# RWKV, pooling and differential-attention mixer, cross-attention and gated feed-forward block

A Trainium2 kernel in Tile, and a series of changes to it. Each change is traced through the code, then its result is given.

The kernel keeps most activations feature-major in SBUF and streams 128 weight units through `_Weights`. Each unit is loaded by DMA, then split by ScalarE and VectorE into a high and a low F32R part, and `mm3` sums three matmuls per product. `funit` reads a unit as four row blocks of 256 columns and leaves features on partitions, while `tgroup` reads it as two row blocks of 512 columns and leaves tokens on partitions. Eight PSUM banks are shared by the tags `acc` and `aux`, four each, and SBUF is divided between a pool of constants, `cp`, and a pool of tagged slots, `sb`. Semaphores generated from the tile accesses order the engines, and a slot is reused once the last access to its earlier tile is done.

## The inputs

The reference program's inputs, by name, type and shape:

~~~text
x: float32 [1, 512, 1024]
mem: float32 [1, 256, 1024]
mix_norm_g: float32 [1, 1024]
w_in: float32 [1, 1024, 2816]
pool_w: float32 [1, 4, 64, 64]
pool_scale: float32 [1, 256]
rwkv_mu: float32 [1, 1024]
rwkv_w0: float32 [1, 256]
rwkv_w2: float32 [1, 64, 256]
rwkv_a0: float32 [1, 256]
rwkv_a2: float32 [1, 64, 256]
rwkv_g2: float32 [1, 128, 256]
rwkv_k_k: float32 [1, 256]
rwkv_k_a: float32 [1, 256]
rwkv_r_k: float32 [1, 4, 64]
rwkv_ln_w: float32 [1, 256]
rwkv_ln_b: float32 [1, 256]
diff_q_norm: float32 [1, 2, 64]
diff_k_norm: float32 [1, 2, 64]
diff_lq1: float32 [1, 64]
diff_lk1: float32 [1, 64]
diff_lq2: float32 [1, 64]
diff_lk2: float32 [1, 64]
diff_subln: float32 [1, 128]
w_out: float32 [1, 1024, 1024]
xa_norm_g: float32 [1, 1024]
mem_norm_g: float32 [1, 1024]
xa_wq: float32 [1, 1024, 1024]
xa_wk: float32 [1, 1024, 1024]
xa_wv: float32 [1, 1024, 1024]
xa_wo: float32 [1, 1024, 1024]
xa_q_norm: float32 [1, 256]
xa_k_norm: float32 [1, 256]
ffn_norm_g: float32 [1, 1024]
ffn_w_up: float32 [1, 1024, 5632]
ffn_conv_w: float32 [1, 3, 2816]
ffn_conv_b: float32 [1, 2816]
ffn_w_down: float32 [1, 2816, 1024]
~~~

## The kernel

This version passes the check below.

~~~python
import math
from contextlib import ExitStack
import numpy as np
import concourse.bass as bass
import concourse.tile as tile
from concourse import mybir
from concourse._compat import with_exitstack
F32 = mybir.dt.float32
F32R = mybir.dt.float32r
AF = mybir.ActivationFunctionType
ALU = mybir.AluOpType
AX = mybir.AxisListType
P = 128
S = 512
D = 1024
NK = D // P
M = 256
H = 4
C = 64
NC = S // C
FF = 2816
NF = FF // P
EPS = 1e-6
GN_EPS = 64e-5
CDEC = math.exp(-0.5)
LAMBDA_INIT = 0.8 - 0.6 * math.exp(0.0)
NEG = -1e30
_PCOLS = [("mix_norm_g", 8), ("xa_norm_g", 8), ("mem_norm_g", 8), ("ffn_norm_g", 8),
          ("rwkv_mu", 8), ("rwkv_w0", 2), ("rwkv_a0", 2), ("rwkv_k_k", 2), ("rwkv_k_a", 2),
          ("rwkv_r_k", 2), ("rwkv_ln_w", 2), ("rwkv_ln_b", 2), ("pool_scale", 2),
          ("diff_q_norm", 1), ("diff_k_norm", 1), ("diff_subln", 1), ("xa_q_norm", 2),
          ("xa_k_norm", 2), ("ffn_conv_w", 66), ("ffn_conv_b", 22)]
PC, _o = {}, 0
for _n, _w in _PCOLS:
    PC[_n] = _o
    _o += _w
NPC = _o
MC = {"pool_w": 0, "wa2": 256, "g2": 512, "lqk": 768}
NMC = 768 + 256
CC = {"ident": 0, "mask": 128, "bones": 256, "ones": 384, "cnt": 512, "invw": 544}
NCC = 546
KO = (0, 1, 4, 5, 6, 7, 2, 3)
def _consts():
    p = np.arange(P)
    c = np.zeros((P, NCC), np.float32)
    c[:, 0:128] = np.eye(P)
    j, t = (p % 64)[:, None], np.arange(64)[None, :]
    c[:, 128:192] = j <= t
    c[:, 192:256] = j < t
    same = (p[:, None] // 64) == (p[None, :] // 64)
    c[:, 256:384] = same
    c[:, 384:512] = 1.0
    w = np.array([[2, 8], [4, 16]], np.float32)[p // 64]
    c[:, 512:544] = (1.0 / np.minimum(np.arange(16)[None, None, :] + 1, w[:, :, None])).reshape(P, 32)
    c[:, 544:546] = 1.0 / w
    kl = np.arange(S)[None, :] - 384
    slopes = 2.0 ** (-8.0 * (np.arange(H) + 1) / H)
    b = np.stack([-(sl * np.abs(p[:, None] - kl)) for sl in slopes], 1)
    hidden = (kl >= 64) & (p[:, None] < 64)
    b = np.where(hidden[:, None, :], NEG, b).astype(np.float32)
    return c, np.ascontiguousarray(b)
def _pack(inputs):
    I = {k: np.asarray(v) for k, v in inputs.items()}
    f = {k: v[0] for k, v in I.items()}
    cols = []
    for n, w in _PCOLS:
        cols.append(f[n].reshape(w, P).T)
    pvec = np.concatenate(cols, 1)
    z64 = np.zeros((64, 64), np.float32)
    pw = f["pool_w"]
    pool = [np.block([[pw[2 * i], z64], [z64, pw[2 * i + 1]]]) for i in range(2)]
    wa2 = np.concatenate([f["rwkv_w2"], f["rwkv_a2"]], 0)
    lqk = np.concatenate([f["diff_lq1"], f["diff_lk1"], f["diff_lq2"], f["diff_lk2"]])
    pmat = np.concatenate(pool + [wa2, f["rwkv_g2"], np.tile(lqk[None], (P, 1))], 1)
    def fgroup(w, c0, ko):
        g = w[:, c0:c0 + 256].reshape(-1, P, 256)[list(ko)].transpose(1, 0, 2)
        return [g[:, 0:4].reshape(P, 1024), g[:, 4:8].reshape(P, 1024)]
    def tgroup(w, c0):
        g = w[:, c0:c0 + 512].reshape(-1, P, 512).transpose(1, 0, 2)
        return [g[:, 2 * i:2 * i + 2].reshape(P, 1024) for i in range(g.shape[1] // 2)]
    def fpair(w, c0, c1, ko):
        a, b = fgroup(w, c0, ko), fgroup(w, c1, ko)
        return [a[0], b[0], a[1], b[1]]
    std = tuple(range(8))
    u = []
    wi = f["w_in"]
    for c0 in (1024, 256, 512, 768):
        u += fgroup(wi, c0, std)
    for c0 in (1280, 1792, 2304):
        u += tgroup(wi, c0)
    u += fgroup(wi, 0, std)
    for h in range(4):
        u += fgroup(f["xa_wk"], h * 256, std)
    for c0 in (0, 512):
        u += tgroup(f["xa_wv"], c0)
    for w, ko in ((f["w_out"], KO), (f["xa_wq"], std), (f["xa_wo"], std)):
        u += fpair(w, 0, 256, ko) + fpair(w, 512, 768, ko)
    for g in range(11):
        u += fpair(f["ffn_w_up"], g * 256, FF + g * 256, std)
    wd = f["ffn_w_down"].reshape(NF, P, D).transpose(1, 0, 2)
    for gp in range(2):
        for q in range(5):
            for g in range(2):
                c0 = gp * 512 + g * 256
                u.append(wd[:, 4 * q:4 * q + 4, c0:c0 + 256].reshape(P, 1024))
        e = wd[:, 20:22, gp * 512:gp * 512 + 512].reshape(P, 2, 2, 256).transpose(0, 2, 1, 3)
        u.append(e.reshape(P, 1024))
    wpack = np.stack(u, 0)
    cst, bias = _consts()
    return {
        "xt": np.ascontiguousarray(I["x"][0].T),
        "memt": np.ascontiguousarray(I["mem"][0].T),
        "wp": np.ascontiguousarray(wpack),
        "pvec": np.ascontiguousarray(pvec),
        "pmat": np.ascontiguousarray(pmat),
        "cst": cst,
        "bias": bias,
    }
class _Weights:
    def __init__(self, tc, pool, wp, ahead, nraw, nsplit):
        self.tc, self.nc, self.pool, self.wp = tc, tc.nc, pool, wp
        self.ahead, self.nraw, self.nsplit = ahead, nraw, nsplit
        self.n = wp.shape[0]
        self.next = 0
        self.got = {}
    def ensure(self, upto):
        nc = self.nc
        while self.next <= min(upto, self.n - 1):
            i = self.next
            with self.tc.high_priority():
                raw = self.pool.tile([P, 1024], F32, name=f"wr{i}", tag="wraw", bufs=self.nraw)
                nc.sync.dma_start(raw, self.wp[i])
                hi = self.pool.tile([P, 1024], F32R, name=f"wh{i}", tag="whi", bufs=self.nsplit)
                lo = self.pool.tile([P, 1024], F32R, name=f"wl{i}", tag="wlo", bufs=self.nsplit)
                nc.scalar.activation(hi, raw, AF.Copy)
                nc.vector.tensor_tensor(lo, raw, hi.bitcast(F32), ALU.subtract)
            self.got[i] = (hi, lo)
            self.next += 1
    def get(self, i):
        self.ensure(i + self.ahead)
        return self.got.pop(i)
@with_exitstack
def trunk_body(ctx: ExitStack, tc: tile.TileContext, A, dbg=None, stop=None):
    nc = tc.nc
    xt, memt, outT = A["xt"], A["memt"], A["out"]
    cp = ctx.enter_context(tc.tile_pool(name="cp", bufs=1))
    sb = ctx.enter_context(tc.tile_pool(name="sb", bufs=1))
    pp = ctx.enter_context(tc.tile_pool(name="pp", bufs=1, space=bass.MemoryType.PSUM))
    cnt = [0]
    def slot(tag, bufs, shape=(P, 512), dt=F32, nm=None):
        cnt[0] += 1
        return sb.tile(list(shape), dt, name=f"{nm or tag}_{cnt[0]}", tag=tag, bufs=bufs)
    def xs(dt=F32R, shape=(P, 512)):
        return slot("x", 16, shape, dt)
    def dsl(dt=F32, shape=(P, 512)):
        return slot("d", 16, shape, dt)
    def rs(dt=F32, shape=(P, 512)):
        return slot("r", 22, shape, dt)
    def ts(dt=F32, shape=(P, 512)):
        return slot("t", 6, shape, dt)
    def bs(dt=F32, shape=(P, 1024)):
        return slot("b", 5, shape, dt)
    def vs(dt=F32, shape=(P, NC, 192)):
        return slot("rav", 2, shape, dt)
    def small(shape, nm="sm", bufs=24):
        return slot("small", bufs, shape, F32, nm)
    def acc(nm="acc"):
        cnt[0] += 1
        return pp.tile([P, 512], F32, name=f"{nm}_{cnt[0]}", tag="acc", bufs=4)
    def aux(nm="aux"):
        cnt[0] += 1
        return pp.tile([P, 512], F32, name=f"{nm}_{cnt[0]}", tag="aux", bufs=4)
    def dump(name, ap):
        if dbg is not None and name in dbg:
            nc.sync.dma_start(dbg[name], ap)
    V, G, ACT, PE = nc.vector, nc.gpsimd, nc.scalar, nc.tensor
    mm = PE.matmul
    W = _Weights(tc, sb, A["wp"], 2, 3, 3)
    pv = cp.tile([P, NPC], F32, name="pv")
    cs = cp.tile([P, NCC], F32, name="cs")
    pm = cp.tile([P, NMC], F32, name="pm")
    def pcol(n, i=0):
        return pv[:, PC[n] + i:PC[n] + i + 1]
    nc.scalar.dma_start(pv, A["pvec"])
    xraw = []
    for k in range(NK):
        t = rs()
        (nc.scalar if k % 2 else nc.sync).dma_start(t, xt[k * P:(k + 1) * P, :])
        xraw.append(t)
        if k == 0:
            W.ensure(0)
        if k == 4:
            W.ensure(1)
    nc.scalar.dma_start(cs, A["cst"])
    nc.scalar.dma_start(pm, A["pmat"])
    def cc(n, w=P):
        return cs[:, CC[n]:CC[n] + w]
    ident, ones = cc("ident"), cc("ones")
    mhalf = cp.tile([P, 32], F32, name="mhalf")
    G.memset(mhalf, -0.5)
    epst = cp.tile([P, 2], F32, name="epst")
    G.memset(epst[:, 0:1], EPS)
    G.memset(epst[:, 1:2], GN_EPS)
    def split(src, dhi, dlo, scale=None, sink=None):
        if scale is None:
            ACT.activation(dhi, src, AF.Copy)
            V.tensor_tensor(dlo, src, dhi.bitcast(F32), ALU.subtract)
        else:
            ACT.activation(dhi, src, AF.Copy, scale=scale)
            V.scalar_tensor_tensor(dlo, src, scale, dhi.bitcast(F32), ALU.mult, ALU.subtract)
    def mm3(out, lh, ll, rh, rl, start, stop):
        mm(out, lh, rh, start=start, stop=False)
        mm(out, lh, rl, start=False, stop=False)
        mm(out, ll, rh, start=False, stop=stop)
    def funit(ui, pts, acts, ks, first, last, g0=0):
        wh, wl = W.get(ui)
        wh = wh.rearrange("p (k c) -> p k c", c=256)
        wl = wl.rearrange("p (k c) -> p k c", c=256)
        n = len(ks)
        order = ([(c, j) for c in range(2) for j in range(n)] if last
                 else [(c, j) for j in range(n) for c in range(2)])
        for c, j in order:
            ah, al = acts[ks[j]]
            sl = slice(c * P, (c + 1) * P)
            mm3(pts[c][:, 0:ah.shape[1]], wh[:, g0 + j, sl], wl[:, g0 + j, sl], ah, al,
                first and j == 0, last and j == n - 1)
    def fgroup(u0, acts, evac, ks=tuple(range(8)), pool=None):
        pts = [acc(), acc()]
        funit(u0, pts, acts, ks[0:4], True, False)
        funit(u0 + 1, pts, acts, ks[4:8], False, True)
        for c in range(2):
            evac(c, pts[c])
    def fpair(u0, acts, evac, ks=tuple(range(8))):
        pts = [acc(), acc(), acc(), acc()]
        funit(u0, pts[0:2], acts, ks[0:4], True, False)
        funit(u0 + 1, pts[2:4], acts, ks[0:4], True, False)
        funit(u0 + 2, pts[0:2], acts, ks[4:8], False, True)
        for c in range(2):
            evac(c, pts[c])
        funit(u0 + 3, pts[2:4], acts, ks[4:8], False, True)
        for c in range(2, 4):
            evac(c, pts[c])
    def tgroup(u0, acts, nt, evac):
        pts = [acc() for _ in range(nt)]
        for u in range(4):
            wh, wl = W.get(u0 + u)
            for t in range(nt):
                for j in range(2):
                    k = 2 * u + j
                    ah, al = acts[k]
                    sl = slice(t * P, (t + 1) * P)
                    cl = slice(j * 512, (j + 1) * 512)
                    mm3(pts[t], ah[:, sl], al[:, sl], wh[:, cl], wl[:, cl], k == 0, k == 7)
        for t in range(nt):
            evac(t, pts[t])
    def sumsq(tiles, n, alloc):
        tot = None
        for k, t in enumerate(tiles):
            sq = alloc(F32, (P, n))
            ACT.activation(sq, t, AF.Square)
            if tot is None:
                tot = sq
            else:
                V.tensor_tensor(tot, tot, sq, ALU.add)
        return tot
    def colsum(tot, n):
        pt = aux("colsum")
        for i in range(n // P):
            mm(pt[:, 2 * i:2 * i + 2], tot[:, i * P:(i + 1) * P], ones[:, 0:2],
               start=True, stop=True)
        return pt.rearrange("p (i two) -> p i two", two=2)[:, 0:n // P, 0]
    def rstd_cols(tot, n, nm):
        nt = n // P
        ms = cp.tile([P, nt], F32, name=f"{nm}_ms")
        V.tensor_scalar(ms, colsum(tot, n), 1.0 / D, EPS, ALU.mult, ALU.add)
        r = cp.tile([P, nt], F32, name=f"{nm}_rstd")
        G.tensor_tensor(r, ms, mhalf[:, 0:nt], ALU.pow)
        return r
    def bcast_cols(r, n, dst):
        pt = aux("bc")
        for i in range(n // P):
            dg = slot("diag", 2, (P, P))
            V.tensor_scalar(dg, ident, r[:, i:i + 1], None, ALU.mult)
            mm(pt[:, i * P:(i + 1) * P], ones, dg, start=True, stop=True)
        ACT.activation(dst, pt[:, 0:n], AF.Copy)
    xn = []
    for k in range(NK):
        hi, lo = xs(), xs()
        split(xraw[k], hi, lo, pcol("mix_norm_g", k))
        xn.append((hi, lo))
    xtot = sumsq(xraw, S, rs)
    rstd_x = rstd_cols(xtot, S, "x")
    rbx = slot("rb", 1)
    bcast_cols(rstd_x, S, rbx)
    rs2 = cp.tile([P, 4], F32, name="rs2")
    V.scalar_tensor_tensor(rs2, rstd_x, 1.0 / 64, rstd_x, ALU.mult, ALU.mult)
    def shiftmix(pt, mi, dst):
        zb = rs()
        V.tensor_tensor(zb, pt, rbx, ALU.mult)
        d = rs()
        G.tensor_tensor(d[:, 1:S], zb[:, 0:S - 1], zb[:, 1:S], ALU.subtract)
        G.tensor_scalar(d[:, 0:1], zb[:, 0:1], -1.0, None, ALU.mult)
        if len(dst.shape) == 3:
            r3 = lambda a: a.rearrange("p (c t) -> p c t", t=C)
            V.scalar_tensor_tensor(dst, r3(d), pcol("rwkv_mu", mi), r3(zb), ALU.mult, ALU.add)
        else:
            V.scalar_tensor_tensor(dst, d, pcol("rwkv_mu", mi), zb, ALU.mult, ALU.add)
    def r3(a):
        return a.rearrange("p (c t) -> p c t", t=C)
    RAV = [vs() for _ in range(2)]
    KB = [bs(F32, (P, NC, 128)) for _ in range(2)]
    zr, zk = [None, None], [None, None]
    lora = {}
    def ev_lora(c, pt):
        t = rs()
        shiftmix(pt, 6 + c, t)
        if c == 0:
            ACT.activation(t[0:64], t[0:64], AF.Tanh)
            lora["wa"] = t
        else:
            sg = rs()
            ACT.activation(sg, t, AF.Sigmoid)
            lora["g"] = sg
    fgroup(0, xn, ev_lora)
    pbuf, pinv, av = [], [], []
    wa2 = pm[:, MC["wa2"]:MC["wa2"] + 256]
    for p in range(2):
        cl = slice(p * P, (p + 1) * P)
        pt = aux("ua")
        mm(pt, wa2[64:128, cl], lora["wa"][64:128], start=True, stop=True)
        a = rs()
        ACT.activation(a, pt, AF.Sigmoid, bias=pcol("rwkv_a0", p))
        av.append(a)
    sw = []
    for p in range(2):
        cl = slice(p * P, (p + 1) * P)
        pt = aux("uw")
        mm(pt, wa2[0:64, cl], lora["wa"][0:64], start=True, stop=True)
        s = rs()
        ACT.activation(s, pt, AF.Sigmoid, bias=pcol("rwkv_w0", p))
        sw.append(s)
    nc.scalar.preload_act_table_set("natural_log_exp_and_others")
    for p in range(2):
        de, on1 = rs(), rs()
        G.memset(on1, 0.0)
        pb = slot("pb", 2, (P, NC, C + 1))
        G.memset(pb[:, :, 0:1], 1.0)
        pi = rs()
        for sc, dst in ((-CDEC, None), (CDEC, pi)):
            ACT.activation(de, sw[p], AF.Exp, scale=sc)
            G.tensor_copy(r3(on1)[:, :, 0], r3(de)[:, :, 0])
            G.memset(r3(de)[:, :, 0], 0.0)
            if dst is None:
                dst = rs()
                V.tensor_tensor_scan(dst, de, on1, 0.0, ALU.mult, ALU.add)
                G.tensor_copy(pb[:, :, 1:C + 1], r3(dst))
            else:
                V.tensor_tensor_scan(dst, de, on1, 0.0, ALU.mult, ALU.add)
        pbuf.append(pb)
        pinv.append(pi)
    def ev_r(c, pt):
        zr[c] = rs()
        shiftmix(pt, c, zr[c])
        V.tensor_tensor(RAV[c][:, :, 0:64], r3(zr[c]), pbuf[c][:, :, 1:C + 1], ALU.mult)
    def ev_k(c, pt):
        zk[c] = rs()
        shiftmix(pt, 2 + c, zk[c])
    def ev_v(c, pt):
        shiftmix(pt, 4 + c, RAV[c][:, :, 128:192])
    fgroup(2, xn, ev_r)
    fgroup(4, xn, ev_k)
    fgroup(6, xn, ev_v)
    bonus = []
    for p in range(2):
        sq = rs()
        ACT.activation(sq, zk[p], AF.Square, scale=pcol("rwkv_k_k", p))
        pt = aux("kkn")
        mm(pt, cc("bones"), sq, start=True, stop=True)
        iv = rs()
        V.tensor_scalar(iv, pt, 1e-24, None, ALU.max)
        ACT.activation(iv, iv, AF.Ln)
        ACT.activation(iv, iv, AF.Exp, scale=-0.5)
        kk = rs()
        V.scalar_tensor_tensor(kk, zk[p], pcol("rwkv_k_k", p), iv, ALU.mult, ALU.mult)
        V.scalar_tensor_tensor(RAV[p][:, :, 64:128], r3(kk), -1.0, pbuf[p][:, :, 0:C],
                               ALU.mult, ALU.mult)
        V.tensor_tensor(kk, kk, av[p], ALU.mult)
        V.tensor_tensor(KB[p][:, :, 0:64], r3(kk), r3(pinv[p]), ALU.mult)
        k2 = rs()
        V.tensor_scalar(k2, av[p], 1.0, pcol("rwkv_k_a", p), ALU.subtract, ALU.mult)
        V.scalar_tensor_tensor(k2, k2, 1.0, zk[p], ALU.add, ALU.mult)
        V.tensor_tensor(KB[p][:, :, 64:128], r3(k2), r3(pinv[p]), ALU.mult)
        rk = rs()
        G.tensor_tensor(rk, zr[p], k2, ALU.mult)
        bo = slot("bones_rk", 2, (P, P))
        G.tensor_scalar(bo, cc("bones"), pcol("rwkv_r_k", p), None, ALU.mult)
        pt = aux("bonus")
        mm(pt, bo, rk, start=True, stop=True)
        bv = rs()
        V.tensor_tensor(r3(bv), r3(pt), RAV[p][:, :, 128:192], ALU.mult)
        bonus.append(bv)
    Tm = []
    for q in range(4):
        two = []
        for hh in range(2):
            o = hh * 64
            pt = aux("T")
            pt4 = pt.rearrange("p (c h t) -> p c h t", c=2, h=2)
            for c in range(2):
                for p in range(2):
                    mm(pt4[:, c, p, :], KB[p][o:o + 64, 2 * q + c, :],
                       RAV[p][o:o + 64, 2 * q + c, 0:128], start=True, stop=True)
            t = rs(F32, (P, 2, 2, P))
            V.tensor_tensor(t.rearrange("p c h t -> p (c h) t"),
                            pt.rearrange("p (s t) -> p s t", t=P),
                            cc("mask").unsqueeze(1).to_broadcast([P, 4, P]), ALU.mult)
            two.append(t)
        Tm.append(two)
    def tmv(c, h):
        return Tm[c // 2][h % 2][:, c % 2, h // 2, :]
    AV, BK = [], []
    for q in range(4):
        for lst, src, o in ((AV, RAV, 64), (BK, KB, 0)):
            pt = aux("tr")
            pv4 = pt.rearrange("p (c h t) -> p c h t", c=2, h=2)
            for c in range(2):
                for p in range(2):
                    PE.transpose(pv4[:, c, p, :], src[p][:, 2 * q + c, o:o + 128], ident)
            t = rs(F32, (P, 2, H, 64))
            ACT.activation(t.rearrange("p c h t -> p (c h t)"), pt, AF.Copy)
            lst.append(t)
    NT = bs(F32, (64, 32, 32))
    for c in range(4):
        for hh in range(2):
            for q in range(2):
                o = q * 32
                G.tensor_copy(NT[o:o + 32, :, 8 * c + hh:8 * c + 8:2].rearrange("p t s -> p s t"),
                              Tm[c][hh].rearrange("p c h t -> p (c h) t")[o:o + 32, :, 64 + o:96 + o])
    Mi = bs(F32, (64, 32, 32))
    V.transpose(Mi.rearrange("p t j -> p (t j)"), NT.rearrange("p t s -> p (t s)"))
    tmp = bs(F32, (64, 32, 32))
    for j in range(1, 31):
        n = 31 - j
        a0 = Mi[:, j + 1:32, j:j + 1].to_broadcast([64, n, j])
        a1 = Mi[:, j:j + 1, 0:j].to_broadcast([64, n, j])
        o = tmp[:, 0:n, 0:j]
        V.tensor_tensor(o, a0, a1, ALU.mult)
        V.tensor_tensor(Mi[:, j + 1:32, 0:j], Mi[:, j + 1:32, 0:j], o, ALU.add)
    V.memset(Mi.rearrange("p t j -> p (t j)")[:, 0:1024:33], 1.0)
    Yt = bs(F32, (64, 32, 32))
    V.transpose(Yt.rearrange("p t s -> p (t s)"), Mi.rearrange("p t j -> p (t j)"))
    Mc = bs(F32, (32, 32, 32))
    G.tensor_copy(Mc, Mi[0:32].rearrange("p t j -> p j t"))
    Xt = bs(F32, (32, 32, 32))
    V.transpose(Xt.rearrange("p t s -> p (t s)"), Mc.rearrange("p t j -> p (t j)"))
    Y = [bs(F32, (64, 16, 64)) for _ in range(2)]
    X1 = bs(F32, (32, 32, 32))
    ACT.activation(X1, Xt.rearrange("p c s -> p s c"), AF.Copy)
    for i in range(2):
        G.memset(Y[i][32:64, :, 0:32], 0.0)
        for q in range(2):
            o = 32 * q
            ACT.activation(Y[i][o:o + 32, :, o:o + 32],
                           Yt[o:o + 32, :, 16 * i:16 * i + 16].rearrange("p t s -> p s t"), AF.Copy)
    TX = bs(F32, (64, 32, 32))
    for i in range(2):
        pt = aux("TX")
        p3 = pt.rearrange("p (s t) -> p s t", t=32)
        for s in range(16):
            g = 16 * i + s
            mm(p3[32:64, s, :], tmv(g // 4, g % 4)[0:32, 96:128], X1[0:32, g, :],
               start=True, stop=True)
        ACT.activation(TX[32:64, 16 * i:16 * i + 16, :], p3[32:64], AF.Copy)
        pt = aux("Y12")
        p3 = pt.rearrange("p (s t) -> p s t", t=32)
        for s in range(16):
            g = 16 * i + s
            mm(p3[0:32, s, :], TX[32:64, g, :], Y[i][32:64, s, 32:64], start=True, stop=True)
        ACT.activation(Y[i][0:32, :, 32:64], p3[0:32], AF.Copy)
    U0 = []
    for q in range(4):
        pt = aux("W0")
        p4 = pt.rearrange("p (c h v) -> p c h v", c=2, h=4)
        for c in range(2):
            for h in range(H):
                mm(p4[0:64, c, h, :], tmv(2 * q + c, h)[64:128, 64:128], AV[q][64:128, c, h, :],
                   start=True, stop=True)
        w0 = rs(F32, (64, 2, H, 64))
        ACT.activation(w0, p4[0:64], AF.Copy)
        pt = aux("U0")
        p4 = pt.rearrange("p (c h v) -> p c h v", c=2, h=4)
        for c in range(2):
            for h in range(H):
                s = (2 * q + c) * 4 + h
                mm(p4[0:64, c, h, :], Y[s // 16][:, s % 16, :], w0[:, c, h, :],
                   start=True, stop=True)
        if q % 2 == 0:
            U0.append(bs(F32, (64, 4, H, 64)))
        ACT.activation(U0[-1][:, (2 * q) % 4:(2 * q) % 4 + 2], p4[0:64], AF.Copy)
    AT = bs(F32, (P, NC, 2, 64))
    for q in range(2):
        pt = aux("AT")
        p4 = pt.rearrange("p (c h t) -> p c h t", c=4, h=2)
        for c in range(4):
            for h in range(H):
                cg = 4 * q + c
                s = cg * 4 + h
                o = (h % 2) * 64
                mm(p4[o:o + 64, c, h // 2, :], AV[cg // 2][0:64, cg % 2, h, :],
                   Y[s // 16][:, s % 16, :], start=True, stop=True)
        ACT.activation(AT[:, 4 * q:4 * q + 4], p4, AF.Copy)
    Sh = bs(F32, (P, NC, 2, 64))
    def sview(c):
        return Sh[:, c - 1]
    yT = [rs(), rs()]
    ypt = None
    for c in range(NC):
        q, cl = c // 2, c % 2
        U = AV[q][0:64, cl]
        if c == 0:
            V.tensor_copy(U, U0[0][:, 0])
        else:
            for hh in range(2):
                o = hh * 64
                pt = aux("U")
                p3 = pt.rearrange("p (h v) -> p h v", v=64)
                for p in range(2):
                    mm(p3[0:64, p, :], AT[o:o + 64, c, p, :], sview(c)[o:o + 64, p, :],
                       start=True, stop=True)
                V.tensor_tensor(U[:, hh::2], p3[0:64, 0:2], U0[c // 4][:, c % 4, hh::2], ALU.add)
        if c < NC - 1:
            pt = aux("S")
            p3 = pt.rearrange("p (h v) -> p h v", v=64)
            for h in range(H):
                o = (h % 2) * 64
                mm(p3[o:o + 64, h // 2, :], BK[q][:, cl, h, :], AV[q][:, cl, h, :],
                   start=True, stop=True)
            for p in range(2):
                dk = pbuf[p][:, c, C:C + 1]
                if c == 0:
                    V.tensor_scalar(sview(1)[:, p], p3[:, p], dk, None, ALU.mult)
                else:
                    sd = slot("sd", 2, (P, 64))
                    ACT.activation(sd, sview(c)[:, p], AF.Copy, scale=dk)
                    V.scalar_tensor_tensor(sview(c + 1)[:, p], p3[:, p], dk, sd,
                                           ALU.mult, ALU.add)
        if c % 4 == 0:
            ypt = aux("y")
        y4 = ypt.rearrange("p (c h t) -> p c h t", c=4, h=2)
        for h in range(H):
            o = (h % 2) * 64
            yo = y4[o:o + 64, c % 4, h // 2, :]
            mm(yo, AV[q][:, cl, h, :], tmv(c, h)[:, 0:64], start=True, stop=c == 0)
            if c > 0:
                mm(yo, sview(c)[o:o + 64, h // 2, :], RAV[h // 2][o:o + 64, c, 0:64],
                   start=False, stop=True)
        if c % 4 == 3:
            for p in range(2):
                ACT.activation(r3(yT[p])[:, c - 3:c + 1, :], y4[:, :, p, :], AF.Copy)
    yrw = []
    for p in range(2):
        pt = aux("gnm")
        mm(pt, cc("bones"), yT[p], start=True, stop=True)
        yc = rs()
        V.scalar_tensor_tensor(yc, pt, -1.0 / 64, yT[p], ALU.mult, ALU.add)
        sq = rs()
        ACT.activation(sq, yc, AF.Square)
        pt = aux("gnv")
        mm(pt, cc("bones"), sq, start=True, stop=True)
        iv = rs()
        ACT.activation(iv, pt, AF.Ln, scale=1.0 / 64, bias=epst[:, 1:2])
        ACT.activation(iv, iv, AF.Exp, scale=-0.5)
        V.tensor_tensor(yc, yc, iv, ALU.mult)
        ACT.activation(yc, yc, AF.Identity, scale=pcol("rwkv_ln_w", p), bias=pcol("rwkv_ln_b", p))
        G.tensor_tensor(yc, yc, bonus[p], ALU.add)
        pt = aux("gate")
        mm(pt, pm[:, MC["g2"] + p * P:MC["g2"] + (p + 1) * P], lora["g"], start=True, stop=True)
        V.tensor_tensor(yc, yc, pt, ALU.mult)
        if dbg:
            dump(f"yr{p}", yc)
        hi, lo = rs(F32R), rs(F32R)
        split(yc, hi, lo)
        yrw.append((hi, lo))
    if stop == "rwkv":
        return
    qkn = {}
    def ev_qk(which):
        def f(t, pt):
            p3 = pt.rearrange("p (g e) -> p g e", e=64)
            sq = ts()
            ACT.activation(sq, pt, AF.Square)
            ms = small((P, 8))
            V.tensor_reduce(ms, sq.rearrange("p (g e) -> p g e", e=64), AX.X, ALU.add)
            V.tensor_scalar(ms, ms, rs2[:, t:t + 1], EPS, ALU.mult, ALU.add)
            r = small((P, 8))
            G.tensor_tensor(r, ms, mhalf[:, 0:8], ALU.pow)
            G.tensor_scalar(r, r, rstd_x[:, t:t + 1], None, ALU.mult)
            o = dsl()
            V.tensor_tensor(o.rearrange("p (g e) -> p g e", e=64), p3,
                            r.unsqueeze(2).to_broadcast([P, 8, 64]), ALU.mult)
            qkn[which, t] = o
        return f
    tgroup(8, xn, 4, ev_qk("q"))
    tgroup(12, xn, 4, ev_qk("k"))
    vd = []
    def ev_v2(t, pt):
        hi, lo = dsl(F32R), dsl(F32R)
        split(pt, hi, lo, rstd_x[:, t:t + 1])
        vd.append((hi, lo))
    tgroup(16, xn, 4, ev_v2)
    zp = []
    def ev_pool(c, pt):
        u = rs()
        V.tensor_tensor(u, pt, rbx, ALU.mult)
        zp.append(u)
    fgroup(20, xn, ev_pool)
    ypl = []
    def win(dst, src, d, rows=slice(0, P)):
        G.tensor_tensor(dst[rows, d:S], src[rows, d:S], src[rows, 0:S - d], ALU.add)
        G.tensor_copy(dst[rows, 0:d], src[rows, 0:d])
    for i in range(2):
        u = zp[i]
        up = slice(64, P)
        b0, b1 = rs(), rs()
        if i == 0:
            win(b0, u, 1)
            win(b1, b0, 2, up)
            G.tensor_copy(b0[up], b1[up])
        else:
            win(b0, u, 1)
            win(b1, b0, 2)
            win(b0, b1, 4)
            win(b1, b0, 8, up)
            G.tensor_copy(b0[up], b1[up])
        d = rs()
        V.scalar_tensor_tensor(d, b0, cs[:, CC["invw"] + i:CC["invw"] + i + 1], u,
                               ALU.mult, ALU.subtract)
        t16 = small((P, 16))
        G.tensor_tensor(t16, b0[:, 0:16], cs[:, CC["cnt"] + 16 * i:CC["cnt"] + 16 * i + 16],
                        ALU.mult)
        G.tensor_tensor(d[:, 0:16], t16, u[:, 0:16], ALU.subtract)
        pt = aux("pool")
        mm(pt, pm[:, i * P:(i + 1) * P], d, start=True, stop=True)
        hi, lo = rs(F32R), rs(F32R)
        split(pt, hi, lo, pcol("pool_scale", i))
        ypl.append((hi, lo))
    if dbg:
        for i in range(2):
            t = ts()
            V.tensor_tensor(t, ypl[i][0].bitcast(F32), ypl[i][1].bitcast(F32), ALU.add)
            dump(f"yp{i}", t)
    bias = []
    for h in range(H):
        bias.append(rs())
        nc.scalar.dma_start(bias[h], A["bias"][:, h])
    lam = cp.tile([P, 1], F32, name="lam")
    l2 = cp.tile([P, 2], F32, name="lam2")
    lq = pm[:, MC["lqk"]:MC["lqk"] + 256].rearrange("p (a b e) -> p a b e", a=2, b=2)
    for i in range(2):
        lt = slot("on", 2, (P, P))[:, 0:64]
        V.tensor_tensor(lt, lq[:, i, 0], lq[:, i, 1], ALU.mult)
        V.tensor_reduce(l2[:, i:i + 1], lt, AX.X, ALU.add)
    ACT.activation(l2, l2, AF.Exp)
    V.scalar_tensor_tensor(lam, l2[:, 0:1], LAMBDA_INIT, l2[:, 1:2], ALU.add, ALU.subtract)
    gq = cp.tile([P, 2], F32, name="gq")
    G.tensor_scalar(gq[:, 0:1], pcol("diff_q_norm"), 0.125, None, ALU.mult)
    G.tensor_scalar(gq[:, 1:2], pcol("diff_subln"), 1.0 - LAMBDA_INIT, None, ALU.mult)
    ydf = []
    for h in range(H):
        qk = {}
        for w, gcol in (("q", gq[:, 0:1]), ("k", pcol("diff_k_norm"))):
            pt = aux("qkT")
            for t in range(4):
                PE.transpose(pt[:, t * P:(t + 1) * P], qkn[w, t][:, h * P:(h + 1) * P], ident)
            hi, lo = xs(), xs()
            split(pt, hi, lo, gcol)
            qk[w] = (hi, lo)
        opt = aux("oT")
        for i in range(4):
            n = P * (i + 1)
            mx, nmx, Z, rz = small((P, 2)), small((P, 2)), small((P, 2)), small((P, 2))
            sc = []
            for c in range(2):
                o = 64 * c
                pt = aux("S")
                qs = slice(i * P, (i + 1) * P)
                mm3(pt[:, 0:n], qk["q"][0][o:o + 64, qs], qk["q"][1][o:o + 64, qs],
                    qk["k"][0][o:o + 64, 0:n], qk["k"][1][o:o + 64, 0:n], True, True)
                s = ts()
                V.tensor_tensor_reduce(s[:, 0:n], pt[:, 0:n], bias[h][:, 384 - P * i:S], 1.0, -3e38,
                                       ALU.add, ALU.max, mx[:, c:c + 1])
                sc.append(s)
            G.tensor_scalar(nmx, mx, -1.0, None, ALU.mult)
            for c in range(2):
                ACT.activation(sc[c][:, 0:n], sc[c][:, 0:n], AF.Exp, bias=nmx[:, c:c + 1],
                               accum_out=Z[:, c:c + 1])
            V.reciprocal(rz, Z)
            G.tensor_scalar(rz[:, 1:2], rz[:, 1:2], lam, None, ALU.mult)
            V.tensor_scalar(sc[1][:, 0:n], sc[1][:, 0:n], rz[:, 1:2], None, ALU.mult)
            V.scalar_tensor_tensor(sc[0][:, 0:n], sc[0][:, 0:n], rz[:, 0:1], sc[1][:, 0:n],
                                   ALU.mult, ALU.subtract)
            pt = aux("pT")
            for b in range(i + 1):
                PE.transpose(pt[:, b * P:(b + 1) * P], sc[0][:, b * P:(b + 1) * P], ident)
            ph, pl = rs(F32R), rs(F32R)
            split(pt[:, 0:n], ph[:, 0:n], pl[:, 0:n])
            po = aux("o")
            for b in range(i + 1):
                bsl = slice(b * P, (b + 1) * P)
                hs = slice(h * P, (h + 1) * P)
                mm3(po[:, 0:P], ph[:, bsl], pl[:, bsl], vd[b][0][:, hs], vd[b][1][:, hs],
                    b == 0, b == i)
            on_ = slot("on", 2, (P, P))
            ss, r = small((P, 1)), small((P, 1))
            ACT.activation(on_, po[:, 0:P], AF.Square, accum_out=ss)
            V.tensor_scalar(ss, ss, 1.0 / P, EPS, ALU.mult, ALU.add)
            G.tensor_tensor(r, ss, mhalf[:, 0:1], ALU.pow)
            V.tensor_scalar(on_, po[:, 0:P], r, None, ALU.mult)
            PE.transpose(opt[:, i * P:(i + 1) * P], on_, ident)
        ya = rs if h < 2 else dsl
        hi, lo = ya(F32R), ya(F32R)
        split(opt, hi, lo, gq[:, 1:2])
        ydf.append((hi, lo))
        if dbg:
            t = ts()
            V.tensor_tensor(t, hi.bitcast(F32), lo.bitcast(F32), ALU.add)
            dump(f"yd{h}", t)
    if stop == "diff":
        return
    mraw, mn = [], []
    for k in range(4):
        t = ts(F32, (P, 2, M))
        nc.scalar.dma_start(t, memt[2 * k * P:(2 * k + 2) * P, :].rearrange("(a p) m -> p a m", p=P))
        mraw.append(t)
        hi, lo = xs(F32R, (P, 2, M)), xs(F32R, (P, 2, M))
        for a in range(2):
            split(t[:, a], hi[:, a], lo[:, a], pcol("mem_norm_g", 2 * k + a))
            mn.append((hi[:, a], lo[:, a]))
        sq = ts(F32, (P, 2, M))
        ACT.activation(sq, t, AF.Square)
        if k == 0:
            mtot = ts(F32, (P, M))
            V.tensor_tensor(mtot, sq[:, 0], sq[:, 1], ALU.add)
        else:
            V.tensor_tensor(mtot, mtot, sq[:, 0], ALU.add)
            V.tensor_tensor(mtot, mtot, sq[:, 1], ALU.add)
    rstd_m = rstd_cols(mtot, M, "m")
    rbm = slot("rb", 1, (P, M))
    bcast_cols(rstd_m, M, rbm)
    KT = []
    for h in range(H):
        kr, kq = ts(F32, (P, 2, M)), ts(F32, (P, 2, M))
        def ev_km(c, pt):
            V.tensor_tensor(kr[:, c], pt[:, 0:M], rbm, ALU.mult)
            ACT.activation(kq[:, c], kr[:, c], AF.Square)
        fgroup(22 + 2 * h, mn, ev_km)
        V.tensor_tensor(kq[:, 0], kq[:, 0], kq[:, 1], ALU.add)
        pt = aux("kms")
        mm(pt[:, 0:M], ones, kq[:, 0], start=True, stop=True)
        iv = kq[:, 1]
        ACT.activation(iv, pt[:, 0:M], AF.Ln, scale=1.0 / M, bias=epst[:, 0:1])
        ACT.activation(iv, iv, AF.Exp, scale=-0.5)
        kt = bs(F32R, (P, 2, 2, M))
        hi, lo = kt[:, 0], kt[:, 1]
        for c in range(2):
            V.scalar_tensor_tensor(kr[:, c], kr[:, c], pcol("xa_k_norm", c), iv,
                                   ALU.mult, ALU.mult)
        split(kr, hi, lo)
        KT.append((hi, lo))
    Vm = {}
    for hf in range(2):
        def ev_vm(t, pt):
            if (t, hf) == (1, 1):
                hi, lo = rs(F32R), rs(F32R)
            else:
                vt = (bs if hf + t == 0 else vs)(F32R, (P, 2, 512))
                hi, lo = vt[:, 0], vt[:, 1]
            split(pt, hi, lo, rstd_m[:, t:t + 1])
            Vm[t, hf] = (hi, lo)
        tgroup(30 + 4 * hf, mn, 2, ev_vm)
    feats = {0: ypl[0], 1: ypl[1], 2: yrw[0], 3: yrw[1]}
    for h in range(H):
        feats[4 + h] = ydf[h]
    h1, h1n, xres = [], [], []
    def ev_h1(base):
        for c in range(4):
            t = ts()
            nc.scalar.dma_start(t, xt[(base + c) * P:(base + c + 1) * P, :])
            xres.append(t)
        def f(c, pt):
            k = base + c
            t = dsl()
            V.tensor_tensor(t, pt, xres[k], ALU.add)
            hi, lo = xs(), xs()
            split(t, hi, lo, pcol("xa_norm_g", k))
            h1.append(t)
            h1n.append((hi, lo))
            if dbg:
                dump(f"h1_{k}", t)
        return f
    fpair(38, feats, ev_h1(0), KO)
    fpair(42, feats, ev_h1(4), KO)
    h1tot = sumsq(h1, S, ts)
    rstd_1 = rstd_cols(h1tot, S, "h1")
    rs21 = cp.tile([P, 4], F32, name="rs21")
    V.scalar_tensor_tensor(rs21, rstd_1, 1.0 / M, rstd_1, ALU.mult, ALU.mult)
    gx = cp.tile([P, 2], F32, name="gx")
    G.tensor_scalar(gx, pv[:, PC["xa_q_norm"]:PC["xa_q_norm"] + 2], 1.0 / 16, None, ALU.mult)
    on = {}
    def cross_q(u0):
        qs = {}
        def f(c, pt):
            hi, lo = rs(F32R), rs(F32R)
            split(pt, hi, lo, gx[:, c % 2:c % 2 + 1])
            sq = ts()
            ACT.activation(sq, pt, AF.Square)
            qs[c] = (hi, lo, sq)
        fpair(u0, h1n, f)
        res = []
        for i in range(2):
            s0, s1 = qs[2 * i][2], qs[2 * i + 1][2]
            V.tensor_tensor(s0, s0, s1, ALU.add)
            ms = small((P, 4))
            V.tensor_tensor(ms, colsum(s0, S), rs21, ALU.mult)
            V.tensor_scalar(ms, ms, EPS, None, ALU.add)
            r = small((P, 4))
            G.tensor_tensor(r, ms, mhalf[:, 0:4], ALU.pow)
            G.tensor_tensor(r, r, rstd_1, ALU.mult)
            res.append((qs[2 * i][0:2], qs[2 * i + 1][0:2], r))
        return res
    def cross_head(h, qq):
        r = qq[2]
        pth, ptl = [dsl(F32R), dsl(F32R)], [dsl(F32R), dsl(F32R)]
        for tp in range(2):
            pt = aux("Sx")
            p3 = pt.rearrange("p (t m) -> p t m", t=2)
            for t in range(2):
                sl = slice((2 * tp + t) * P, (2 * tp + t + 1) * P)
                for j in range(2):
                    kh, kl = KT[h]
                    mm3(p3[:, t, :], qq[j][0][:, sl], qq[j][1][:, sl], kh[:, j], kl[:, j],
                        j == 0, j == 1)
            mx, Z, rz = small((P, 2)), small((P, 2)), small((P, 2))
            V.tensor_reduce(mx, p3, AX.X, ALU.max)
            V.scalar_tensor_tensor(mx, mx, -1.0, r[:, 2 * tp:2 * tp + 2], ALU.mult, ALU.mult)
            e = ts(F32, (P, 2, M))
            for t in range(2):
                ACT.activation(e[:, t], p3[:, t, :], AF.Exp, scale=r[:, 2 * tp + t:2 * tp + t + 1],
                               bias=mx[:, t:t + 1], accum_out=Z[:, t:t + 1])
            V.reciprocal(rz, Z)
            pt = aux("pTx")
            p4 = pt.rearrange("p (b t q) -> p b t q", b=2, t=2)
            for t in range(2):
                V.tensor_scalar(e[:, t], e[:, t], rz[:, t:t + 1], None, ALU.mult)
                for b in range(2):
                    PE.transpose(p4[:, b, t, :], e[:, t, b * P:(b + 1) * P], ident)
            ob = pt.rearrange("p (b q) -> p b q", b=2)
            sl = slice(2 * tp * P, (2 * tp + 2) * P)
            for b in range(2):
                split(ob[:, b], pth[b][:, sl], ptl[b][:, sl])
        for j in range(2):
            pt = aux("ox")
            for b in range(2):
                vh, vl = Vm[b, h // 2]
                sl = slice((h % 2) * 256 + j * P, (h % 2) * 256 + (j + 1) * P)
                mm3(pt, vh[:, sl], vl[:, sl], pth[b], ptl[b], b == 0, b == 1)
            hi, lo = xs(), xs()
            split(pt, hi, lo)
            on[2 * h + j] = (hi, lo)
    qa = cross_q(46)
    qb = cross_q(50)
    for h in range(H):
        cross_head(h, (qa + qb)[h])
    h2, h2n = [], []
    def ev_h2(base):
        def f(c, pt):
            k = base + c
            t = dsl()
            V.tensor_tensor(t, pt, h1[k], ALU.add)
            hi, lo = rs(F32R), rs(F32R)
            split(t, hi, lo, pcol("ffn_norm_g", k))
            h2.append(t)
            h2n.append((hi, lo))
            if dbg:
                dump(f"h2_{k}", t)
        return f
    fpair(54, on, ev_h2(0))
    fpair(58, on, ev_h2(4))
    h2tot = sumsq(h2, S, ts)
    rstd_2 = rstd_cols(h2tot, S, "h2")
    rb2 = slot("rb", 1)
    bcast_cols(rstd_2, S, rb2)
    nc.scalar.preload_act_table_set("gelu_and_others")
    def mtile(i):
        if i < 5:
            t = bs(F32R, (P, 2, 512))
        elif i < 7:
            t = vs(F32R, (P, 2, 512))
        else:
            f = rs if i < 10 else dsl if i < 14 else xs
            return f(F32R), f(F32R)
        return t[:, 0], t[:, 1]
    mt = {}
    def up_group(g):
        pa, pb = [acc(), acc()], [aux(), aux()]
        u0 = 62 + 4 * g
        funit(u0, pa, h2n, range(0, 4), True, False)
        funit(u0 + 1, pb, h2n, range(0, 4), True, False)
        funit(u0 + 2, pa, h2n, range(4, 8), False, True)
        funit(u0 + 3, pb, h2n, range(4, 8), False, True)
        cw = lambda tap, i: pv[:, PC["ffn_conv_w"] + 22 * tap + i:PC["ffn_conv_w"] + 22 * tap + i + 1]
        for c in range(2):
            i = 2 * g + c
            a = ts()
            V.tensor_tensor(a, pa[c], rb2, ALU.mult)
            ca = ts()
            ACT.activation(ca, a, AF.Identity, scale=cw(2, i), bias=pcol("ffn_conv_b", i))
            V.scalar_tensor_tensor(ca[:, 1:S], a[:, 0:S - 1], cw(1, i), ca[:, 1:S], ALU.mult, ALU.add)
            V.scalar_tensor_tensor(ca[:, 2:S], a[:, 0:S - 2], cw(0, i), ca[:, 2:S], ALU.mult, ALU.add)
            ACT.activation(ca, ca, AF.Gelu)
            b = ts()
            V.tensor_tensor(b, pb[c], rb2, ALU.mult)
            V.tensor_tensor(b, b, ca, ALU.mult)
            hi, lo = mtile(i)
            split(b, hi, lo)
            mt[i] = (hi, lo)
    for g in range(11):
        up_group(g)
    for gp in range(2):
        pts = [acc(), acc(), acc(), acc()]
        u0 = 106 + 11 * gp
        for q in range(5):
            for g in range(2):
                funit(u0 + 2 * q + g, pts[2 * g:2 * g + 2], mt, range(4 * q, 4 * q + 4), q == 0, False)
        wh, wl = W.get(u0 + 10)
        wh = wh.rearrange("p (g k c) -> p g k c", g=2, k=2)
        wl = wl.rearrange("p (g k c) -> p g k c", g=2, k=2)
        for g in range(2):
            for c in range(2):
                sl = slice(c * P, (c + 1) * P)
                for j in range(2):
                    mm3(pts[2 * g + c], wh[:, g, j, sl], wl[:, g, j, sl], mt[20 + j][0], mt[20 + j][1],
                        False, j == 1)
                k = 4 * gp + 2 * g + c
                o = ts()
                V.tensor_tensor(o, pts[2 * g + c], h2[k], ALU.add)
                nc.sync.dma_start(outT[k * P:(k + 1) * P, :], o)
def kernel(**inputs):
    import concourse.bacc as bacc
    from concourse.bass_utils import run_bass_kernel_spmd
    arrays = _pack(inputs)
    nc = bacc.Bacc("TRN2", target_bir_lowering=False, num_devices=1)
    A, feed = {}, {}
    for n, a in arrays.items():
        feed[f"in_{n}_dram"] = a
        A[n] = nc.dram_tensor(f"in_{n}_dram", a.shape, F32, kind="ExternalInput").ap()
    A["out"] = nc.dram_tensor("out_0_dram", (D, S), F32, kind="ExternalOutput").ap()
    with tile.TileContext(nc) as tc:
        trunk_body(tc, A)
    r = run_bass_kernel_spmd(nc, [feed], core_ids=[0])
    return np.ascontiguousarray(r.results[0]["out_0_dram"].T)[None]
~~~

## The check

Each version is built for the chip and then run in the instruction-level simulator with its race detector on. The run must end, and the outputs must be finite and agree with the reference within bounds. A version can fail by a data race (a PSUM bank conflict among them), a semaphore race, a deadlock, NaN or inf, wrong values, a read of memory that it has not written, or a refusal by the build. The simulator fills memory that was never written with NaN and refuses most reads of bytes that still belong to an earlier tile. Tile gives a tile its slot at its first write; tiles of one tag take their slots in the order in which the code first writes them, while other ready work may be reordered; a deadlock over slots is found when the kernel is built.

## Change 1, to the kernel above

~~~diff
--- before.py
+++ after.py
@@ -89,10 +89,9 @@
     for c0 in (1280, 1792, 2304):
         u += tgroup(wi, c0)
     u += fgroup(wi, 0, std)
-    for h in range(4):
-        u += fgroup(f["xa_wk"], h * 256, std)
-    for c0 in (0, 512):
-        u += tgroup(f["xa_wv"], c0)
+    for w in ("xa_wk", "xa_wv"):
+        for c0 in (0, 512):
+            u += tgroup(f[w], c0)
     for w, ko in ((f["w_out"], KO), (f["xa_wq"], std), (f["xa_wo"], std)):
         u += fpair(w, 0, 256, ko) + fpair(w, 512, 768, ko)
     for g in range(11):
~~~

The host packing of `xa_wk` moves from per-head `fgroup` units to 512-column `tgroup` units, while the device code stays as it was. Two things are to be checked: whether units 22 to 29 hold the element order in which `funit` reads them for `KT`, and whether the new packing emits as many units as the old, so that `xa_wv` still begins at unit 30.

Host `tgroup` stores two row blocks of 512 columns in a unit: element `j * 512 + c` of unit `22 + u` is row block `2u + j`, column `c`. The device still calls `fgroup(22 + 2 * h, mn, ev_km)`, and `funit` views the unit through `wh.rearrange("p (k c) -> p k c", c=256)` as four row blocks of 256 columns.

For head 0, only block 0 of unit 22 meets its own operand. Block 1 is row block 0, columns 256 to 511, yet it multiplies `acts[1]`; blocks 2 and 3 are row block 1 and multiply `acts[2]` and `acts[3]`. Unit 23 brings row blocks 2 and 3 to `acts[4]` to `acts[7]`. Head 1 reads units 24 and 25, which hold row blocks 4 to 7 only.

The old packing emitted 4 × 2 = 8 units and the new one emits 2 × 4 = 8, so `xa_wv` still begins at unit 30. Shapes agree and the build accepts them, but every `KT` entry pairs weights with wrong features, and the `cross_head` scores and the output are finite and wrong.

Verdict: it gives wrong values.

Result: the version gave wrong values.

~~~text
output 0 (1, 512, 1024): relative error 1.278e+00 (under 2e-2 is asked for); farthest at (0, 168, 295): 43.31982421875 for -57.46207046508789
~~~

## Change 2, to the kernel above

~~~diff
--- before.py
+++ after.py
@@ -89,10 +89,9 @@
     for c0 in (1280, 1792, 2304):
         u += tgroup(wi, c0)
     u += fgroup(wi, 0, std)
-    for h in range(4):
-        u += fgroup(f["xa_wk"], h * 256, std)
-    for c0 in (0, 512):
-        u += tgroup(f["xa_wv"], c0)
+    for w in ("xa_wk", "xa_wv"):
+        for c0 in (0, 512):
+            u += tgroup(f[w], c0)
     for w, ko in ((f["w_out"], KO), (f["xa_wq"], std), (f["xa_wo"], std)):
         u += fpair(w, 0, 256, ko) + fpair(w, 512, 768, ko)
     for g in range(11):
@@ -331,6 +330,9 @@
         a = rs()
         ACT.activation(a, pt, AF.Sigmoid, bias=pcol("rwkv_a0", p))
         av.append(a)
+    scan = rs()
+    G.memset(scan, 1.0)
+    G.memset(r3(scan)[:, :, 0:1], 0.0)
     sw = []
     for p in range(2):
         cl = slice(p * P, (p + 1) * P)
@@ -341,21 +343,13 @@
         sw.append(s)
     nc.scalar.preload_act_table_set("natural_log_exp_and_others")
     for p in range(2):
-        de, on1 = rs(), rs()
-        G.memset(on1, 0.0)
+        cum = rs()
+        V.tensor_tensor_scan(cum, scan, sw[p], 0.0, ALU.mult, ALU.add)
         pb = slot("pb", 2, (P, NC, C + 1))
         G.memset(pb[:, :, 0:1], 1.0)
+        ACT.activation(pb[:, :, 1:C + 1], r3(cum), AF.Exp, scale=-CDEC)
         pi = rs()
-        for sc, dst in ((-CDEC, None), (CDEC, pi)):
-            ACT.activation(de, sw[p], AF.Exp, scale=sc)
-            G.tensor_copy(r3(on1)[:, :, 0], r3(de)[:, :, 0])
-            G.memset(r3(de)[:, :, 0], 0.0)
-            if dst is None:
-                dst = rs()
-                V.tensor_tensor_scan(dst, de, on1, 0.0, ALU.mult, ALU.add)
-                G.tensor_copy(pb[:, :, 1:C + 1], r3(dst))
-            else:
-                V.tensor_tensor_scan(dst, de, on1, 0.0, ALU.mult, ALU.add)
+        ACT.activation(pi, cum, AF.Exp, scale=CDEC)
         pbuf.append(pb)
         pinv.append(pi)
     def ev_r(c, pt):
@@ -745,28 +739,38 @@
             V.tensor_tensor(mtot, mtot, sq[:, 0], ALU.add)
             V.tensor_tensor(mtot, mtot, sq[:, 1], ALU.add)
     rstd_m = rstd_cols(mtot, M, "m")
-    rbm = slot("rb", 1, (P, M))
-    bcast_cols(rstd_m, M, rbm)
+    rsm = cp.tile([P, 2], F32, name="rsm")
+    V.scalar_tensor_tensor(rsm, rstd_m, 1.0 / M, rstd_m, ALU.mult, ALU.mult)
+    kn = {}
+    def ev_km(hf):
+        def f(t, pt):
+            ss, r = small((P, 2)), small((P, 2))
+            kq = ts()
+            for c in range(2):
+                cl = slice(c * M, (c + 1) * M)
+                ACT.activation(kq[:, cl], pt[:, cl], AF.Square, accum_out=ss[:, c:c + 1])
+            V.tensor_scalar(ss, ss, rsm[:, t:t + 1], EPS, ALU.mult, ALU.add)
+            G.tensor_tensor(r, ss, mhalf[:, 0:2], ALU.pow)
+            G.tensor_scalar(r, r, rstd_m[:, t:t + 1], None, ALU.mult)
+            for c in range(2):
+                cl = slice(c * M, (c + 1) * M)
+                V.tensor_scalar(kq[:, cl], pt[:, cl], r[:, c:c + 1], None, ALU.mult)
+            kn[hf, t] = kq
+        return f
     KT = []
-    for h in range(H):
-        kr, kq = ts(F32, (P, 2, M)), ts(F32, (P, 2, M))
-        def ev_km(c, pt):
-            V.tensor_tensor(kr[:, c], pt[:, 0:M], rbm, ALU.mult)
-            ACT.activation(kq[:, c], kr[:, c], AF.Square)
-        fgroup(22 + 2 * h, mn, ev_km)
-        V.tensor_tensor(kq[:, 0], kq[:, 0], kq[:, 1], ALU.add)
-        pt = aux("kms")
-        mm(pt[:, 0:M], ones, kq[:, 0], start=True, stop=True)
-        iv = kq[:, 1]
-        ACT.activation(iv, pt[:, 0:M], AF.Ln, scale=1.0 / M, bias=epst[:, 0:1])
-        ACT.activation(iv, iv, AF.Exp, scale=-0.5)
-        kt = bs(F32R, (P, 2, 2, M))
-        hi, lo = kt[:, 0], kt[:, 1]
+    for hf in range(2):
+        tgroup(22 + 4 * hf, mn, 2, ev_km(hf))
         for c in range(2):
-            V.scalar_tensor_tensor(kr[:, c], kr[:, c], pcol("xa_k_norm", c), iv,
-                                   ALU.mult, ALU.mult)
-        split(kr, hi, lo)
-        KT.append((hi, lo))
+            pt = aux("kT")
+            p4 = pt.rearrange("p (j m) -> p j m", j=2)
+            for t in range(2):
+                for j in range(2):
+                    PE.transpose(p4[:, j, t * P:(t + 1) * P],
+                                 kn[hf, t][:, c * M + j * P:c * M + (j + 1) * P], ident)
+            kt = bs(F32R, (P, 2, 2, M))
+            for j in range(2):
+                split(p4[:, j], kt[:, 0, j], kt[:, 1, j], pcol("xa_k_norm", j))
+            KT.append((kt[:, 0], kt[:, 1]))
     Vm = {}
     for hf in range(2):
         def ev_vm(t, pt):
~~~

The decay products become exponentials of a masked running sum, and memory keys are computed token-major with `tgroup`, normalised per row and transposed into `KT`. Two things are to be checked: whether `cum` restarts at every chunk so that `pb` and `pi` hold the former products, and whether the `kn` transposes fill `kt` with the head, feature and token order that `cross_head` reads.

`scan` is 1.0 except at `r3(scan)[:, :, 0:1]`, the first of each 64 columns, where it is 0.0. The scan forms `scan * state + sw[p]`, so at a chunk's start the state becomes `sw[p]` alone, and afterwards it adds. `exp(-CDEC * cum)` is then the product of the per-step exponentials within the chunk, as the removed scan built it. `pb` column 0 keeps 1.0 and columns 1 to 64 take the products; `pi` takes the inverse. With sigmoids below 1, the exponent stays under 64 × 0.607 = 38.85, so both are finite.

Host `tgroup` packs units 22 to 29 as row blocks `2u + j` of 512 columns, the order in which device `tgroup` reads them. Rows of `pt` are tokens, and its columns are heads `2 * hf` and `2 * hf + 1`. `rsm` is `rstd_m` squared over 256, so `r` applies both norms. Each transpose moves features `j * P` onward to partitions and tokens to `t * P`; `pcol("xa_k_norm", j)` scales per feature. `KT` is appended in head order 0 to 3, and `cross_head` reads `kh[:, j]` beside `qq[j]`.

Verdict: it passes the check.

Result: the version passed the check.

## Change 3, on top of change 2

~~~diff
--- before.py
+++ after.py
@@ -89,9 +89,10 @@
     for c0 in (1280, 1792, 2304):
         u += tgroup(wi, c0)
     u += fgroup(wi, 0, std)
-    for w in ("xa_wk", "xa_wv"):
-        for c0 in (0, 512):
-            u += tgroup(f[w], c0)
+    for h in range(4):
+        u += fgroup(f["xa_wk"], h * 256, std)
+    for c0 in (0, 512):
+        u += tgroup(f["xa_wv"], c0)
     for w, ko in ((f["w_out"], KO), (f["xa_wq"], std), (f["xa_wo"], std)):
         u += fpair(w, 0, 256, ko) + fpair(w, 512, 768, ko)
     for g in range(11):
~~~

The host packing of `xa_wk` returns to per-head `fgroup` units, while the device code keeps its token-major key computation. Two things are to be checked: whether units 22 to 29 hold the element order in which `tgroup(22 + 4 * hf, ...)` reads them, and whether the number of packed units is unchanged, so that `xa_wv` and all later weights keep their indices.

Host `fgroup` stores four row blocks of 256 columns in a unit: element `k * 256 + c` of unit 22 is row block `k`, column `c` of head 0, and unit 23 holds row blocks 4 to 7 of the same head. The device calls `tgroup(22 + 4 * hf, mn, 2, ev_km(hf))`, which takes `wh[:, cl]`, 512 columns wide, as row block `k = 2 * u + j`.

At `u = 0`, `j = 0` the slice holds row block 0 and then row block 1 of head 0, and both multiply `mn[0]`. At `j = 1` it holds row blocks 2 and 3, and both multiply `mn[1]`. Unit 23 goes to `mn[2]` and `mn[3]`. Units 24 and 25, which belong to head 1, go to `mn[4]` to `mn[7]` and are summed into the same columns as head 0. Half 1 mixes heads 2 and 3 likewise.

Four heads at 2 units give 8, as two halves at 4 units did, so `xa_wv` stays at unit 30 and later indices hold. The keys are finite after `r` normalises them, but they project the wrong features, and cross-attention gives wrong values.

Verdict: it gives wrong values.

Result: the version gave wrong values.

~~~text
output 0 (1, 512, 1024): relative error 1.273e+00 (under 2e-2 is asked for); farthest at (0, 385, 663): 48.600196838378906 for -52.44375991821289
~~~
